# A change to a kernel

A Trainium2 kernel in raw Bass. Each change is traced through the code before it is run; then its result is given, and at the end why.

## The inputs

From the reference program:

~~~python
D_MODEL = 1024
BATCH = 1
SEQ = 512
DEPTH = 2
N_MIXERS = 2
N_RET_LAYERS = (DEPTH + 1) // 2
N_CONV_LAYERS = DEPTH // 2
RET_HEADS = 4
RET_DK = 256
RET_DV = 512
RET_QK = RET_HEADS * RET_DK
RET_V = RET_HEADS * RET_DV
RET_IN = 2 * RET_QK + 2 * RET_V
RET_CHUNK = 128
ROPE_BASE = 10000.0
CONV_WIDTH = 31
MOE_GROUPS = 4
MOE_EXPERTS_PER_GROUP = 8
MOE_EXPERTS = MOE_GROUPS * MOE_EXPERTS_PER_GROUP
MOE_TOPK = 2
MOE_FF = 512
MOE_BLOCK = 128
NORM_EPS = 1e-6
kernel_name = "hybrid_retention_conformer_hmoe"
_drawn_inputs = setup_inputs
def setup_inputs(seed: int = 0) -> dict:
    key = jax.random.key(seed)
    ks = iter(jax.random.split(key, 32))
    D = D_MODEL
    f32 = jnp.float32
    def nrm(shape, scale):
        return jax.random.normal(next(ks), shape, f32) * scale
    x = jax.random.normal(next(ks), (BATCH, SEQ, D), f32)
    offs = jax.random.randint(next(ks), (BATCH, 1), 0, 1024, dtype=jnp.int32)
    positions = (jnp.arange(SEQ, dtype=jnp.int32)[None, :] + offs).astype(jnp.int32)
    return {
        "x": x,
        "positions": positions,
        "norm_mix_g": 1.0 + nrm((DEPTH, D), 0.01),
        "norm_ffn_g": 1.0 + nrm((DEPTH, D), 0.01),
        "ret_w_in": nrm((N_RET_LAYERS, D, RET_IN), D ** -0.5),
        "ret_head_g": 1.0 + nrm((N_RET_LAYERS, RET_V), 0.01),
        "ret_w_out": nrm((N_RET_LAYERS, RET_V, D), RET_V ** -0.5),
        "conv_w_pw1": nrm((N_CONV_LAYERS, D, 2 * D), D ** -0.5),
        "conv_b_pw1": nrm((N_CONV_LAYERS, 2 * D), 0.01),
        "conv_w_dw": nrm((N_CONV_LAYERS, CONV_WIDTH, D), CONV_WIDTH ** -0.5),
        "conv_b_dw": nrm((N_CONV_LAYERS, D), 0.01),
        "conv_ln_g": 1.0 + nrm((N_CONV_LAYERS, D), 0.01),
        "conv_ln_b": nrm((N_CONV_LAYERS, D), 0.01),
        "conv_w_pw2": nrm((N_CONV_LAYERS, D, D), D ** -0.5),
        "conv_b_pw2": nrm((N_CONV_LAYERS, D), 0.01),
        "moe_w_rg": nrm((DEPTH, D, MOE_GROUPS), D ** -0.5),
        "moe_b_rg": nrm((DEPTH, MOE_GROUPS), 0.01),
        "moe_w_re": nrm((DEPTH, D, MOE_EXPERTS), D ** -0.5),
        "moe_b_re": nrm((DEPTH, MOE_EXPERTS), 0.01),
        "moe_w_gate": nrm((DEPTH, MOE_EXPERTS, D, MOE_FF), D ** -0.5),
        "moe_w_up": nrm((DEPTH, MOE_EXPERTS, D, MOE_FF), D ** -0.5),
        "moe_w_down": nrm((DEPTH, MOE_EXPERTS, MOE_FF, D), MOE_FF ** -0.5),
        "final_norm_g": 1.0 + nrm((D,), 0.01),
    }
def setup_inputs(seed=0):
    import zlib
    import numpy as np
    out = dict(_drawn_inputs(seed))
    spreads = {}
    factors = {'ret_head_g': 12.794,
     'conv_b_pw1': 3.908,
     'conv_b_dw': 3.539,
     'conv_ln_g': 33.315,
     'conv_ln_b': 32.31,
     'conv_b_pw2': 21.432,
     'moe_b_rg': 15.118,
     'final_norm_g': 32.057,
     'norm_ffn_g': 5.572,
     'moe_b_re': 4.593}
    for name, (base, spread) in spreads.items():
        noise = np.random.default_rng([zlib.crc32(name.encode()), seed]).standard_normal(out[name].shape)
        drawn = base * np.exp(spread * noise) if base else spread * noise
        out[name] = jnp.asarray(drawn.astype(out[name].dtype))
    for name, factor in factors.items():
        out[name] = (out[name] * factor).astype(out[name].dtype)
    return out
~~~

## The kernel

This version passes the check below. Parts that the changes do not touch are left out, as marked.

~~~python
from contextlib import ExitStack
import numpy as np
import concourse.bass as bass
from concourse import mybir
ALU = mybir.AluOpType
ACT = mybir.ActivationFunctionType
F32 = mybir.dt.float32
F32R = mybir.dt.float32r
I32 = mybir.dt.int32
U32 = mybir.dt.uint32
AX = mybir.AxisListType.X
P = 128
S = 512
D = 1024
NT = S // P
KT = D // P
HEADS, DK, DV = 4, 256, 512
QK, RV = HEADS * DK, HEADS * DV
WIDTH = 31
# ... lines 20 to 25 left out
BLK = 32
QW = D // 4
GRP = 8
NBLK = 72
# ... lines 30 to 33 left out
NWT = 4
TILES = 8
C_ID, C_TRI, C_ONE, C_IOTA, C_MOD = 0, 128, 256, 384, 456
C_INV, C_QOFF, C_REV4, C_REV32, C_A = 584, 585, 586, 590, 622
C_EYE, C_HALVES, NCONST = 630, 662, 698
G_MIX, G_FFN, G_HEAD, B_PW1, B_DW, LN_G, LN_B, W_DW = 0, 16, 32, 48, 64, 72, 80, 88
G_ROWS = W_DW + KT * WIDTH
NPAR = G_ROWS + NL * KT
# ... lines 42 to 44 left out
HELD = (15, 13)
# ... lines 46 to 52 left out
        self.eng, self.sem, self.n = eng, sem, 0
# ... lines 54 to 61 left out
def program(nc, x_in, pos_in, const_in, decay_in, par_in, w_qk, w_v, w_g, w_out, w_pw1, w_pw2, b_pw2,
            w_router, b_router, w_gu0, w_gu1, w_down, g_final, tok_in, out):
    with ExitStack() as ctx:
        def sb(name, shape, dt=F32):
            return ctx.enter_context(nc.sbuf_tensor(name, shape, dt))
        def sem(name):
            return ctx.enter_context(nc.semaphore(name))
# ... lines 69 to 72 left out
        ps = ctx.enter_context(nc.psum_tensor("ps", [P, 8, 512], F32))
# ... lines 74 to 78 left out
        area_a_at = next_tensor()
        area_a = sb("area_a", [P, 4096])
        area_b_at = next_tensor()
        area_b = sb("area_b", [P, KT * (S + PAD)])
        area_c_at = next_tensor()
        area_c = sb("area_c", [P, 6144])
        trig_at = next_tensor()
        trig = sb("trig", [P, 2, S])
        const = sb("const", [P, NCONST])
        par = sb("par", [P, NPAR])
        wr = sb("wr", [P, NL, KT, NG + NE])
        bias_2 = sb("bias_2", [P, D])
# ... lines 91 to 112 left out
        oT_hi = over("oT_hi", [P, NT, S], area_a_at, 2048)
        oT_lo = over("oT_lo", [P, NT, S], area_c_at, 2048)
# ... lines 115 to 121 left out
        ident = const[:, C_ID:C_ID + P]
        ones = const[:, C_ONE:C_ONE + P]
        eps = small[:, 0:1]
        ss = small[:, 4:8]
        rt = small[:, 8:12]
        rstd = small[:, 12:16]
        group_exp = small[:, 48:64]
        expert_exp = small[:, 16:20]
        ss_first, ss_bias = small[:, 41:45], small[:, 20:24]
# ... lines 131 to 137 stand in the diff
        sg = area_b[:, 2048:4096].rearrange("p (j s) -> p j s", j=NT)
        uT = area_b[:, :].rearrange("p (c s) -> p c s", c=KT)
        qT = area_c[:, 0:1024].rearrange("p (d s) -> p d s", d=2)
        kT = area_c[:, 1024:2048].rearrange("p (d s) -> p d s", d=2)
        tmp = area_c[:, 2048:4096].rearrange("p (d s) -> p d s", d=4)
        ang, turns, low, wrap = (tmp[:, n, :] for n in range(4))
        sin, cos = trig[:, 0, :], trig[:, 1, :]
        decay = area_c[:, 4096:6144].rearrange("p (h s) -> p h s", h=HEADS)
        z = area_c[:, 0:4096].rearrange("p (c s) -> p c s", c=KT)
# ... lines 147 to 167 left out
        gfin = bias_2[:, :]
# ... lines 169 to 171 left out
        const_loaded = sem("const_loaded")
        first_loaded = sem("first_loaded")
        decay_loaded = sem("decay_loaded")
        par_loaded = sem("par_loaded")
        router_loaded = sem("router_loaded")
        pos_loaded = sem("pos_loaded")
        gfin_loaded = sem("gfin_loaded")
        out_stored = sem("out_stored")
        dve_link = sem("dve_link")
        act_link = sem("act_link")
        root_ready = sem("root_ready")
        x_root_ready, x_scale_ready = sem("x_root_ready"), sem("x_scale_ready")
        xn_ready = sem("xn_ready")
        hT_mm = sem("hT_mm")
        hT_even = sem("hT_even")
        hT_odd = sem("hT_odd")
        hi_ready, lo_ready, tile_used = sem("hi_ready"), sem("lo_ready"), sem("tile_used")
        hThi_ready, hTlo_ready, oTlo_ready = sem("hThi_ready"), sem("hTlo_ready"), sem("oTlo_ready")
# ... lines 190 to 212 stand in the diff
            both(n) for n in ("slots_hot", "slots_spread", "tok_loaded", "slot_known", "tok_hot", "y_split", "y_rounded", "first_mm", "second_mm", "added"))
        gu_half = both("gu_half")
        hgT_ready, gu_mm, silu_ready, act_ready, aT_ready, y_mm = (
            both(n) for n in ("hgT_ready", "gu_mm", "silu_ready", "act_ready", "aT_ready", "y_mm"))
# ... lines 217 to 221 left out
        in_conv = [32, 32, 16, 16, 0, 0, 0, 0, 0]
        ret_tiles = HEADS * 4 * TILES
        pw1_tiles = 4 * TILES
        def diagonal(c, n):
# ... lines 226 to 232 stand in the diff
            def load_slot(s, w):
                sp.dma_start(places[s], w).then_inc(slot_loaded[s], 16)
            qk_all, v_all, g_all, o_all = (w.rearrange("h p c -> (h p) c") for w in (w_qk, w_v, w_g, w_out))
            sp.dma_start(const[:, :], const_in).then_inc(const_loaded, 16)
            for i in range(NT):
                sp.dma_start(x[:, i, :], x_in[i * P:(i + 1) * P, :]).then_inc(x_loaded[i], 16)
            sp.dma_start(ring[:, 0, 0:1024], w_qk[0, :, 0:1024]).then_inc(first_loaded, 16)
            sp.dma_start(ring[:, 0, 1024:SLOT], w_qk[0, :, 1024:SLOT]).then_inc(slot_loaded[0], 16)
            sp.dma_start(area_b[:, 0:S].bitcast(I32), pos_in.partition_broadcast(P)).then_inc(pos_loaded, 16)
            load_slot(1, w_v[0])
# ... lines 243 to 249 stand in the diff
            with sp.Fori(1, HEADS) as h:
                sp.wait_ge(lo_ready, 4 * TILES * h - 3 * TILES)
                load_slot(0, qk_all[bass.ds(h * P, P), :])
                sp.wait_ge(lo_ready, 4 * TILES * h - 2 * TILES)
                load_slot(1, v_all[bass.ds(h * P, P), :])
                sp.wait_ge(lo_ready, 4 * TILES * h - TILES)
                load_slot(2, g_all[bass.ds(h * P, P), :])
                sp.wait_ge(lo_ready, 4 * TILES * h)
                load_slot(3, o_all[bass.ds(h * P, P), :])
            def first_experts(l, tiles):
                sources = [(w_gu0, 0), (w_gu1, 0), (w_down, 0), (w_gu0, 1), (w_gu1, 1), (w_down, 1)]
                for s, (w, e) in enumerate(sources):
                    if s < 4:
                        sp.wait_ge(lo_ready, tiles[s])
                    elif s == 4:
                        sp.wait_ge(tile_used, NWT + tiles[4])
                    load_slot(s, w[l, e])
            first_experts(0, [ret_tiles - n * TILES for n in (3, 2, 1, 0, 0)])
            for l in range(NL):
# ... lines 269 to 272 left out
                    load_slot(6, w_gu0[l, 2])
                    load_slot(7, w_gu1[l, 2])
                sp.wait_ge(logitT_mm[l], 1)
                load_slot(8, w_down[l, 2])
# ... lines 277 to 284 stand in the diff
                        upto = sp.value_load(cum[0:1, bass.ds(DEPTH * turn + (n - 2), 1)], min_val=1, max_val=NBLK - 1)
                        e = DEPTH * turn + n
                        sp.wait_ge(gu_half[l], upto)
                        load_slot(s_gu0, gu0_l[bass.ds(e * P, P), :])
                        sp.wait_ge(gu_mm[l], upto)
                        load_slot(s_gu1, gu1_l[bass.ds(e * P, P), :])
                        sp.wait_ge(y_mm[l], upto)
                        load_slot(s_down, down_l[bass.ds(e * P, P), :])
# ... lines 293 to 310 left out
                if l == 0:
                    for n in range(2):
                        sp.wait_ge(lo_ready, ret_tiles + (n + 1) * TILES)
                        load_slot(n, w_pw2[n])
                    split = ret_tiles + pw1_tiles
                    sp.wait_ge(lo_ready, split)
# ... lines 317 to 360 left out
        def _(act):
# ... lines 362 to 371 left out
            def norm_hi(n, m, gain, tiles=range(KT)):
                for k in tiles:
                    act.wait_ge(hT_mm, KT * n + k + 1)
                    nc.scalar.activation(hT_hi[:, k, :], ps[:, k, :], ACT.Copy,
                                         scale=par[:, gain + k:gain + k + 1]).then_inc(hThi_ready, 1)
            def first_half(added, count):
                for i in range(NT):
                    act.wait_ge(added, count + i + 1)
                    link.sent(nc.scalar.activation(area_a[:, i * 512:(i + 1) * 512], x[:, i, 0:512], ACT.Square,
                                                   accum_out=ss_first[:, i:i + 1]))
                link.wait()
                link.done(nc.scalar.activation(ss_bias, ss_first, ACT.Identity, bias=eps, scale=1.0 / D))
            def turned_x(n, added, count):
                def turned(k):
# ... lines 386 to 391 left out
                def root(i):
                    nc.scalar.activation(rt[:, i:i + 1], ss[:, i:i + 1], ACT.Sqrt, bias=ss_bias[:, i:i + 1],
                                         scale=1.0 / D).then_inc(root_ready, 1)
# ... lines 395 to 407 left out
            def expert_norm(l):
                nc.scalar.activation(small[:, 40:41], small[:, 0:1], ACT.Exp)
                act.wait_ge(rstd_ready[l], 1)
# ... lines 411 to 413 left out
            def expert_blocks(l):
                act.wait_ge(exp_arg[l], 1)
                nc.scalar.activation(group_exp, group_exp, ACT.Exp).then_inc(exp_ready[l], 1)
                act.wait_ge(exp_arg[l], 2)
                nc.scalar.activation(expert_exp, expert_exp, ACT.Exp).then_inc(exp_ready[l], 1)
                act.wait_ge(slots_hot[l], 1)
                nc.scalar.copy(slot_hot_r[:, :, :].rearrange("p j (g s) -> p j g s", g=4),
                               hgT[:, :, :].unsqueeze(2).to_broadcast([P, 8, 4, BLK])).then_inc(slots_spread[l], 1)
                act.wait_ge(cum_ready[l], 1)
                total = act.value_load(cum[0:1, NE:NE + 1], min_val=NE, max_val=NBLK - 1)
                act.wait_ge(idx_ready[l], 1)
                with act.Fori(0, total) as t:
                    act.wait_ge(gu_mm[l], t + 1)
                    nc.scalar.activation(sg_e[:, :], ps[:, 2, 0:P], ACT.Silu).then_inc(silu_ready[l], 1)
                    act.wait_ge(y_mm[l], t + 1)
                    act.wait_ge(second_mm[l], t + 1)
                    nc.scalar.activation(y_hi[:, :], ps[:, 3, P:P + QW], ACT.Copy,
                                         scale=slots[:, bass.ds(t + NBLK, 1)]).then_inc(y_rounded[l], 1)
            act.dma_start(par[:, :], par_in).then_inc(par_loaded, 16)
            act.wait_ge(pad_zero, 1)
            nc.scalar.activation(small[:, 40:41], small[:, 0:1], ACT.Copy, scale=small[:, 1:2])
# ... lines 435 to 441 stand in the diff
                if h == 0:
                    act.wait_ge(first_loaded, 16)
                    split(0, 0, 1)
                    norm_hi(0, 0, G_MIX, range(2, 3))
                    split(0, 1, 2)
                    norm_hi(0, 0, G_MIX, range(3, KT))
                    act.wait_ge(slot_loaded[0], 16)
                    split(0, 2, NWT)
# ... lines 450 to 452 left out
                if h == 0:
                    for i in range(NT):
                        act.wait_ge(x_loaded[i], 16)
                        link.sent(nc.scalar.activation(xn[:, i, :], x[:, i, :], ACT.Square,
                                                       accum_out=x_ss[:, i:i + 1]))
                    act.wait_ge(pad_zero, 1)
                    link.wait()
                    nc.scalar.activation(x_rt, x_ss, ACT.Sqrt, bias=eps, scale=1.0 / D).then_inc(x_root_ready, 1)
# ... lines 461 to 465 left out
                split(1, 0, TILES)
                act.wait_ge(slot_loaded[2], 16 * h + 16)
                split(2, 0, NWT)
                act.wait_ge(tile_used, 4 * TILES * h + (2 * TILES + NWT))
                if h == 0:
                    act.wait_ge(x_scale_ready, 1)
                for i in range(NT):
                    nc.scalar.activation(v[:, i, :], ps[:, B + i, :], ACT.Copy, scale=x_rstd2[:, i:i + 1]) \
                        .then_inc(v_ready, 1)
# ... lines 475 to 496 stand in the diff
            expert_blocks(0)
            def split_conv(first, last):
                for n in range(first, last):
                    if n % TILES == 0:
                        s = n // TILES % 4
                        act.wait_ge(slot_loaded[s], expert_base(1, s) - in_conv[s] + (16 if n < pw1_tiles else 32))
                    split_hi(ret_tiles + n, n % NWT, n // TILES % 4, tile_column(False, n % TILES))
            split_conv(0, 2)
            nc.scalar.activation(small[:, 40:41], small[:, 0:1], ACT.Sqrt)
# ... lines 506 to 510 left out
            for j in range(4):
                split_conv((j + 1) * TILES, (j + 1) * TILES + NWT)
                act.wait_ge(tile_used, ret_tiles + (j + 1) * TILES + NWT)
                for c in (2 * j, 2 * j + 1):
                    if c >= 2:
                        act.wait_ge(u_ready, c - 1)
                    nc.scalar.activation(sig[:, c % 2, :], ps[:, 4 * (j % 2) + 2 + c % 2, :], ACT.Sigmoid,
                                         bias=par[:, B_PW1 + KT + c:B_PW1 + KT + c + 1]).then_inc(sig_ready, 1)
# ... lines 519 to 521 left out
            for c in range(4):
                nc.scalar.activation(z[:, c, :], ps[:, c, :], ACT.Identity,
                                     bias=par[:, B_DW + c:B_DW + c + 1]).then_inc(z_ready, 1)
            act.wait_ge(half_mm, 1)
            nc.scalar.copy(sums, ps[:, 0, :]).then_inc(half_ready, 1)
            act.wait_ge(shift_mm, 1)
            nc.scalar.activation(shift, ps[:, 1, :], ACT.Copy, scale=-2.0 / (BLK * D)).then_inc(shift_ready, 1)
            for c in range(4):
                act.wait_ge(shifted, c + 1)
                nc.scalar.activation(z_squares[:, c, :], z[:, c, :], ACT.Square).then_inc(squared, 1)
            act.wait_ge(conv_mm, 2)
            for c in (4, 5):
                nc.scalar.activation(z[:, c, :], ps[:, c, :], ACT.Identity,
                                     bias=par[:, B_DW + c:B_DW + c + 1]).then_inc(z_ready, 1)
# ... lines 536 to 542 left out
            nc.scalar.activation(mean.rearrange("p (g s) -> p g s", g=4), ps[:, 4:8, 0:P], ACT.Copy,
                                 scale=1.0 / BLK).then_inc(mean_ready, 1)
            for k in range(KT):
                act.wait_ge(zn_ready, k + 1)
                nc.scalar.activation(z[:, k, :], z[:, k, :], ACT.Silu, bias=par[:, LN_B + k:LN_B + k + 1],
                                     scale=par[:, LN_G + k:LN_G + k + 1]).then_inc(zh_ready, 1)
# ... lines 549 to 559 left out
        def _(pe):
# ... lines 561 to 583 left out
            def product(number, bank, weights_stand, operand=None, begin=True, last=True, tiles=range(TILES),
                        split=None, turned=None, done=None):
                tokens = operand or (hT_hi, hT_lo)
                for k in tiles:
                    w = (w_hi[:, k % NWT, :], w_lo[:, k % NWT, :])
                    pe.wait_ge(lo_ready, number(k) + 1)
                    if split is not None:
                        pe.wait_ge(hThi_ready, split[0] + k + 1)
                        pe.wait_ge(hTlo_ready, split[0] + k + 1)
                    if turned is not None:
                        pe.wait_ge(oT_ready, turned + (k + 1))
                        pe.wait_ge(oTlo_ready, turned + (k + 1))
                    row = k % 4 if operand else k
                    for m in range(4):
                        if split is not None and k == tiles[0] and 0 < m < split[1]:
                            pe.wait_ge(hTlo_ready, split[0] + m + 1)
                        cols = slice(m * P, (m + 1) * P)
                        start, stop = begin and k == tiles[0], last and k == tiles[-1]
                        if weights_stand:
                            ins = three(ps[:, bank + m, :], [t[:, cols] for t in w], [t[:, row, :] for t in tokens],
                                        start, stop)
                        else:
                            ins = three(ps[:, bank + m, :], [t[:, row, cols] for t in tokens], w, start, stop)
                        if done is not None and k == tiles[-1] and m < 3:
                            ins.then_inc(done, 1)
                    ins.then_inc(tile_used, 1)
# ... lines 610 to 650 left out
            def put_rows(half, bank, done):
                for i in range(2):
                    cols = slice((2 * half + i) * P, (2 * half + i + 1) * P)
                    for n, part in enumerate((y_hi, y_lo)):
                        for g in range(4):
                            rows = slice(32 * g, 32 * g + 32)
                            last = nc.tensor.matmul(ps[:, bank + g, i * QW:(i + 1) * QW], slot_tok[rows, cols],
                                                    part[rows, :], start=(i == 0 and n == 0), stop=(i == 1 and n == 1),
                                                    tile_position=(32 * g, 0))
                last.then_inc(done, 1)
            def one_block(l, t, turn, s_gu0, s_gu1, s_down):
# ... lines 662 to 664 left out
                for n, (s, done) in enumerate(((s_gu0, gu_half), (s_gu1, gu_mm))):
                    pe.wait_ge(slot_loaded[s], 16 * turn + (expert_base(l, s) + 16))
                    for k in range(KT // 2):
                        for g in range(4):
                            last = nc.tensor.matmul(ps[32 * g:32 * g + 32, 2, 0:256], hgT[:, n * (KT // 2) + k, :],
                                                    gate_up[n][:, k, :, g * P:(g + 1) * P],
                                                    start=(n == 0 and k == 0), stop=(n == 1 and k == KT // 2 - 1),
                                                    tile_position=(0, 32 * g))
# ... lines 673 to 712 left out
            pe.sem_inc(tile_used, NWT)
            pe.wait_ge(const_loaded, 16)
            for i in range(NT):
                pe.wait_ge(x_loaded[i], 16)
                for k in range(KT):
                    last = nc.tensor.transpose(ps[:, k, i * P:(i + 1) * P], x[:, i, k * P:(k + 1) * P], ident)
                    if i == NT - 1:
# ... lines 720 to 763 stand in the diff
            pe.wait_ge(combined, 2)
            stay_awake(0, 1)
            pe.wait_ge(combined, NT)
            turn_norm(2)
            for j in range(4):
                if j >= 2:
                    pe.wait_ge(u_ready, 2 * j - 2)
                product(lambda k: ret_tiles + j * TILES + k, 4 * (j % 2), True, split=(KT, 4))
            def sum_channels(bank, tiles, first, begin, end):
# ... lines 773 to 791 left out
            for m in range(ROUNDS):
                pe.wait_ge(u_ready, (6, 8)[m])
                for n in range(WIDTH - HELD[m]):
                    if m == 1 and n == 5:
                        pe.wait_ge(z_ready, 4)
# ... lines 797 to 847 left out
        def _(dve):
# ... lines 849 to 906 left out
            def route(l):
# ... lines 908 to 987 left out
                dve.wait_ge(idx_mm[l], 1)
# ... lines 989 to 998 left out
                V.sem_inc(idx_ready[l], 1)
# ... lines 1000 to 1003 left out
            def expert_blocks(l, n):
                total = dve.value_load(cum[0:1, NE:NE + 1], min_val=NE, max_val=NBLK - 1)
                with dve.Fori(0, total) as t:
# ... lines 1007 to 1018 left out
                    add_tile(3, 4).then_inc(added[l], 1)
                    dve.wait_ge(y_rounded[l], t + 1)
                    V.scalar_tensor_tensor(out=y_lo[:, :], in0=ps[:, 3, P:P + QW],
# ... lines 1022 to 1028 stand in the diff
                    dve.wait_ge(added[l], 4 * total + (i + 1))
                    add_tile(i, 4 if i > 1 else 0).then_inc(combined, 1)
                    if i > 1:
                        scale_norm(n, [i - 2])
# ... lines 1033 to 1037 left out
            V.sem_inc(x_added, 4)
            norm_lo(0, 0, G_MIX, range(KT // 2, KT))
            V.sem_inc(x_added, 4)
# ... lines 1041 to 1045 left out
            link.done(V.tensor_scalar(turns, turns, ROUND, None, ALU.subtract))
            for n, part in enumerate(TURN):
                link.done(V.scalar_tensor_tensor(out=ang, in0=turns, scalar=-part, in1=ang, op0=ALU.mult, op1=ALU.add))
            V.tensor_scalar(sin, ang, PI, -PI, ALU.min, ALU.max).then_inc(trig_arg, 1)
            link.done(V.tensor_scalar(low, ang, TWO_PI / 4, None, ALU.add))
            link.done(V.tensor_scalar(wrap, low, PI, -TWO_PI, ALU.is_gt, ALU.mult))
            link.done(V.tensor_tensor(low, low, wrap, ALU.add))
            V.tensor_scalar(cos, low, PI, -PI, ALU.min, ALU.max).then_inc(trig_arg, 1)
            dve.wait_ge(x_root_ready, 1)
# ... lines 1055 to 1114 stand in the diff
            for n, lot in ((0, range(KT)), (DIAGS, range(4, KT))):
                for c in lot:
                    at = W_DW + c * WIDTH + HELD[c // 4] + n
                    many = min(DIAGS, WIDTH - HELD[c // 4] - n)
                    dst = diag_more[:, c::KT, :][:, 0:many, :] if n else diag[:, c, 0:many, :]
                    V.tensor_tensor(dst, const[:, C_EYE:C_EYE + BLK].unsqueeze(1).to_broadcast([P, many, BLK]),
                                    par[:, at:at + many].unsqueeze(2).to_broadcast([P, many, BLK]),
                                    ALU.mult).then_inc(diag_ready, 1)
            link.wait()
            def glu(j):
                for c in (2 * j, 2 * j + 1):
                    dve.wait_ge(sig_ready, c + 1)
                    V.scalar_tensor_tensor(out=uT[:, c, PAD:PAD + S], in0=ps[:, 4 * (j % 2) + c % 2, :],
                                           scalar=par[:, B_PW1 + c:B_PW1 + c + 1], in1=sig[:, c % 2, :],
                                           op0=ALU.add, op1=ALU.mult).then_inc(u_ready, 1)
            glu(0)
            taps = steps = 0
            for m in range(ROUNDS):
                for pair in range(2):
                    if m == 1:
                        dve.wait_ge(u_ready, 6 + 2 * pair)
                    last = [0, 0]
                    for k in range(HELD[m]):
                        if m == 1 and pair == 1 and k == 8:
                            dve.wait_ge(shift_ready, 1)
                            for c in range(4):
                                V.tensor_tensor(z[:, c, :], z[:, c, :], shift, ALU.add).then_inc(shifted, 1)
                        for c in (2 * pair, 2 * pair + 1):
# ... lines 1143 to 1145 left out
                            if steps in (1, 1 + 2 * HELD[0]):
                                dve.wait_ge(u_ready, 2 + 2 * pair)
                            at = W_DW + (4 * m + c) * WIDTH + k
# ... lines 1149 to 1233 left out
    decay = np.zeros((HEADS, P, S), np.float64)
    for h in range(HEADS):
        decay[h] = np.where(gap >= 0, (1.0 - 2.0 ** (-5.0 - h)) ** np.maximum(gap, 0), 0.0) * DK ** -0.5
# ... lines 1237 to 1241 left out
    const, decay = shape_constants()
# ... lines 1243 to 1249 left out
    par = np.concatenate([columns(a["norm_mix_g"]), columns(a["norm_ffn_g"]), columns(a["ret_head_g"]),
                          columns(a["conv_b_pw1"]), columns(crossed(a["conv_b_dw"])),
                          columns(crossed(a["conv_ln_g"])), columns(crossed(a["conv_ln_b"])), taps,
                          strips(a["norm_ffn_g"])], axis=1)
# ... lines 1254 to 1283 left out
~~~

## The check

Each version is built for the chip and then run in the instruction-level simulator with its race detector on. The run must end, and the outputs must be finite and agree with the reference within bounds. A version can fail by a data race, a semaphore race, a deadlock, NaN or inf, wrong values, a read of memory that it has not written, or a refusal by the build. The simulator fills memory that was never written with NaN and refuses most reads of bytes that still belong to an earlier tile. The race detector takes semaphore waits and drains, with what follows from them, as order. Queue order serves between TensorE's matmuls and transposes, except in the row-tile case below; on another engine it does not order a compute instruction's write after an earlier compute instruction's read, whatever the distance. It also counts as data races, when nothing orders them, two engines on one PSUM bank and 32-partition quadrant, reads included; two matmuls from different row tiles of one tiling mode into one bank and quadrant; and two Pool instructions in which different Q7 cores both read or both write the same 16 partitions, the cores being counted from each operand's start partition. A wait on an engine's compute instruction covers its earlier compute instructions. Most reads of SBUF or PSUM bytes last written under another tensor's name are refused, padding included.

## Change 1, to the kernel above

~~~diff
--- before.py
+++ after.py
@@ -131,7 +131,9 @@
         x_rstd, x_rstd2, x_eps, x_ss, x_rt = (small[:, n:n + 4] for n in range(20, 40, 4))
         xn = area_a[:, :].rearrange("p (i d) -> p i d", i=NT)
         sT = area_a[:, 0:2048].rearrange("p (j s) -> p j s", j=NT)
-        squares = area_a[:, 2048:4096].rearrange("p (f s) -> p f s", f=NT)
+        squares = area_c[:, 0:2048].rearrange("p (f s) -> p f s", f=NT)
+        square_sums = area_c[:, 0:S]
+        x_rstd_rows = bias_2[:, 0:S]
         diag = area_a[:, :].rearrange("p (c n i) -> p c n i", c=KT, n=DIAGS)
         diag_more = trig[:, :, :].rearrange("p a (m i) -> p (a m) i", i=BLK)
         v = area_b[:, 0:2048].rearrange("p (j s) -> p j s", j=NT)
@@ -190,23 +192,26 @@
         combined = sem("combined")
         trig_arg = sem("trig_arg")
         trig_ready = sem("trig_ready")
-        sc_mm, pv_mm, tr_mm = (sem(n) for n in ("sc_mm", "pv_mm", "tr_mm"))
+        sc_mm, pv_mm = (sem(n) for n in ("sc_mm", "pv_mm"))
         rot_ready, sT_ready, on_ready, x_added = (
             sem(n) for n in ("rot_ready", "sT_ready", "on_ready", "x_added"))
         v_ready, sg_ready, oroot_ready, oT_ready = (
             sem(n) for n in ("v_ready", "sg_ready", "oroot_ready", "oT_ready"))
-        act_head, dve_head, dve_norm = sem("act_head"), sem("dve_head"), sem("dve_norm")
+        dve_head, dve_norm = sem("dve_head"), sem("dve_norm")
+        rstd_spread, rows_mm, rows_copied = sem("rstd_spread"), sem("rows_mm"), sem("rows_copied")
+        g_scaled, o_squared, sums_o, sums_copied, sums_turned, o_var = (
+            sem(n) for n in ("g_scaled", "o_squared", "sums_o", "sums_copied", "sums_turned", "o_var"))
         diag_ready, held_ready, conv_mm, zv_ready, half_mm, half_ready, shift_mm, shift_ready, shifted, squared_v, sums_mm, mean_known, mean_ready, scale_known, scale_mm = (
             sem(n) for n in ("diag_ready", "held_ready", "conv_mm", "zv_ready", "half_mm", "half_ready", "shift_mm", "shift_ready", "shifted", "squared_v", "sums_mm", "mean_known", "mean_ready", "scale_known", "scale_mm"))
-        sig_ready, u_ready, z_ready, mean_mm, centred, squared, var_ready, var_mm, lnroot_ready, zn_ready, \
+        sig_ready, u_ready, z_ready, mean_mm, centred, squared, var_ready, lnroot_ready, zn_ready, \
             zh_ready, pw2_mm, x2_added, pad_zero, dve_conv = (
-                sem(n) for n in ("sig_ready", "u_ready", "z_ready", "mean_mm", "centred", "squared", "var_ready", "var_mm",
+                sem(n) for n in ("sig_ready", "u_ready", "z_ready", "mean_mm", "centred", "squared", "var_ready",
                                  "lnroot_ready", "zn_ready", "zh_ready", "pw2_mm", "x2_added", "pad_zero",
                                  "dve_conv"))
         def both(name):
             return sems(name, NL)
-        wts_ready, rstd_ready, logitT_ready, logitT_mm, logit_mm, exp_arg, exp_ready, onehot_ready, rank_mm, cum_ready, spread_ready, idx_mm, idx_ready = (
-            both(n) for n in ("wts_ready", "rstd_ready", "logitT_ready", "logitT_mm", "logit_mm", "exp_arg", "exp_ready", "onehot_ready", "rank_mm", "cum_ready",
+        rstd_ready, logitT_ready, logitT_mm, logit_mm, exp_arg, exp_ready, onehot_ready, rank_mm, cum_ready, spread_ready, idx_mm, idx_ready = (
+            both(n) for n in ("rstd_ready", "logitT_ready", "logitT_mm", "logit_mm", "exp_arg", "exp_ready", "onehot_ready", "rank_mm", "cum_ready",
                               "spread_ready", "idx_mm", "idx_ready"))
         hot_step, rows_known, pick_mm, staged = (both(n) for n in ("hot_step", "rows_known", "pick_mm", "staged"))
         slots_hot, slots_spread, tok_loaded, slot_known, tok_hot, y_split, y_rounded, first_mm, second_mm, added = (
@@ -226,7 +231,7 @@
             return diag[:, c, n, :] if n < DIAGS else diag_more[:, (n - DIAGS) * KT + c, :]
         def tile_column(output, k):
             return (k % 4) * D + (k // 4) * 512 if output else k * 512
-        banks_of = [(0, 4), (4, 0)]
+        A, B = 0, 4
         block = ctx.enter_context(nc.Block())
         @block.sync
         def _(sp):
@@ -243,7 +248,6 @@
             sp.dma_start(decay[:, :, :], decay_in.rearrange("h p s -> p h s")).then_inc(decay_loaded, 16)
             load_slot(2, w_g[0])
             sp.dma_start(wr[:, :, :, :], w_router).then_inc(router_loaded, 16)
-            sp.dma_start(bias_2[:, :], b_pw2.partition_broadcast(P)).then_inc(router_loaded, 16)
             sp.dma_start(bias_r[:, :, :].rearrange("p l e -> p (l e)"), b_router.partition_broadcast(P)) \
                 .then_inc(router_loaded, 16)
             load_slot(3, w_out[0])
@@ -277,8 +281,7 @@
                 sp.wait_ge(cum_ready[l], 1)
                 sp.wait_ge(idx_mm[l], 1)
                 sp.dma_start(tok_number, tok_in.partition_broadcast(P)).then_inc(tok_loaded[l], 16)
-                if l == 1:
-                    sp.dma_start(gfin, g_final.partition_broadcast(P)).then_inc(gfin_loaded, 16)
+                sp.dma_start(bias_2[:, :], (g_final if l else b_pw2).partition_broadcast(P)).then_inc(gfin_loaded, 16)
                 with sp.Fori(1, LOOPED // DEPTH) as turn:
                     for n in range(DEPTH):
                         s_gu0, s_gu1, s_down = slots_of[n]
@@ -435,7 +438,6 @@
             act.wait_ge(par_loaded, 16)
             norm_hi(0, 0, G_MIX, range(0, 2))
             for h in range(HEADS):
-                A, B = banks_of[h % 2]
                 def split(s, first, last):
                     for k in range(first, last):
                         split_hi(4 * TILES * h + (s * TILES + k), k % NWT, s, tile_column(s == 3, k))
@@ -475,22 +477,21 @@
                 split(2, NWT, TILES)
                 act.wait_ge(slot_loaded[3], 16 * h + 16)
                 split(3, 0, NWT)
-                act.wait_ge(tile_used, 4 * TILES * h + (3 * TILES + NWT))
-                for i in range(NT):
-                    nc.scalar.activation(sg[:, i, :], ps[:, A + i, :], ACT.Silu, scale=x_rstd[:, i:i + 1]) \
-                        .then_inc(sg_ready, 1)
-                for i in range(NT):
-                    act.wait_ge(pv_mm, 4 * h + (i + 1))
-                    nc.scalar.activation(squares[:, i, :], ps[:, B + i, :], ACT.Square,
-                                         accum_out=ss[:, i:i + 1]).then_inc(act_head, 1)
-                    act.wait_ge(act_head, 4 * h + (i + 1))
-                    nc.scalar.activation(rt[:, i:i + 1], ss[:, i:i + 1], ACT.Sqrt, bias=x_eps[:, i:i + 1],
-                                         scale=1.0 / DV).then_inc(oroot_ready, 1)
                 for f in range(NT):
-                    act.wait_ge(tr_mm, 4 * h + (f + 1))
-                    nc.scalar.activation(oT_hi[:, f, :], ps[:, A + f, :], ACT.Copy,
-                                         scale=par[:, 4 * h + G_HEAD + f:4 * h + G_HEAD + f + 1]).then_inc(oT_ready, 1)
-                split(3, NWT, TILES)
+                    act.wait_ge(g_scaled, 4 * h + (f + 1))
+                    nc.scalar.activation(sg[:, f, :], sg[:, f, :], ACT.Silu).then_inc(sg_ready, 1)
+                for f in range(NT):
+                    act.wait_ge(pv_mm, 4 * h + (f + 1))
+                    nc.scalar.activation(squares[:, f, :], ps[:, B + f, :], ACT.Square).then_inc(o_squared, 1)
+                    act.wait_ge(on_ready, 4 * h + (f + 1))
+                    nc.scalar.copy(oT_hi[:, f, :], sg[:, f, :]).then_inc(oT_ready, 1)
+                split(3, NWT, NWT + 1)
+                act.wait_ge(sums_o, h + 1)
+                nc.scalar.copy(square_sums, ps[:, B, :]).then_inc(sums_copied, 1)
+                split(3, NWT + 1, NWT + 3)
+                act.wait_ge(o_var, h + 1)
+                nc.scalar.activation(rt, ss, ACT.Sqrt).then_inc(oroot_ready, 1)
+                split(3, NWT + 3, TILES)
             first_half(x_added, 8 * HEADS)
             turned_x(1, x_added, 8 * HEADS + 4)
             expert_norm(0)
@@ -720,44 +721,56 @@
                         last.then_inc(hT_mm, 1)
             pe.wait_ge(hTlo_ready, 1)
             stay_awake(0, 3)
-            with pe.Fori(0, HEADS // 2) as pair:
-                for odd in range(2):
-                    h, A, B = 2 * pair + odd, *banks_of[odd]
-                    def tile(s):
-                        return lambda k: 4 * TILES * h + (s * TILES + k)
-                    pe.wait_ge(x_added, 8 * h + 4)
-                    product(tile(0), A, True, split=(0, 4))
-                    pe.wait_ge(x_added, 8 * h + 8)
-                    product(tile(1), B, False)
-                    pe.wait_ge(rot_ready, 4 * h + 4)
-                    product(tile(2), A, False, last=False, tiles=range(TILES // 2))
+            for h in range(HEADS):
+                def tile(s):
+                    return lambda k: 4 * TILES * h + (s * TILES + k)
+                pe.wait_ge(x_added, 8 * h + 4)
+                if h == 0:
+                    product(tile(0), A, True, split=(0, 4), last=False, tiles=range(TILES - 1))
+                    pe.wait_ge(x_added, 8)
+                    pe.wait_ge(rstd_spread, NT)
+                    nc.tensor.matmul(ps[:, B + 3, :], ones, sg[:, 0, :], start=True, stop=True).then_inc(rows_mm, 1)
+                    product(tile(0), A, True, split=(0, 0), begin=False, tiles=range(TILES - 1, TILES))
+                    pe.wait_ge(rows_copied, 1)
+                else:
+                    product(tile(0), A, True)
+                pe.wait_ge(x_added, 8 * h + 8)
+                product(tile(1), B, False)
+                pe.wait_ge(rot_ready, 4 * h + 4)
+                product(tile(2), A, True, last=False, tiles=range(TILES // 2))
+                for j in range(NT):
+                    pe.wait_ge(v_ready, 4 * h + (j + 1))
+                    for d in range(2):
+                        last = nc.tensor.matmul(ps[:, B + j, 0:S - j * P], kT[:, d, j * P:(j + 1) * P],
+                                                qT[:, d, j * P:S], start=(d == 0), stop=(d == 1))
+                    last.then_inc(sc_mm, 1)
+                product(tile(2), A, True, begin=False, tiles=range(TILES // 2, TILES))
+                pe.wait_ge(sT_ready, 4 * h + 4)
+                for f in range(NT):
                     for j in range(NT):
-                        pe.wait_ge(v_ready, 4 * h + (j + 1))
-                        for d in range(2):
-                            last = nc.tensor.matmul(ps[:, B + j, 0:S - j * P], kT[:, d, j * P:(j + 1) * P],
-                                                    qT[:, d, j * P:S], start=(d == 0), stop=(d == 1))
-                        last.then_inc(sc_mm, 1)
-                    product(tile(2), A, False, begin=False, tiles=range(TILES // 2, TILES))
-                    pe.wait_ge(sT_ready, 4 * h + 4)
-                    for i in range(NT):
-                        for j in range(i + 1):
-                            last = nc.tensor.matmul(ps[:, B + i, :], sT[:, j, i * P:(i + 1) * P], v[:, j, :],
-                                                    start=(j == 0), stop=(j == i))
-                        last.then_inc(pv_mm, 1)
-                    for i in range(NT):
-                        pe.wait_ge(on_ready, 4 * h + (i + 1))
-                        if i == 0:
-                            pe.wait_ge(sg_ready, 4 * h + 4)
-                        for f in range(NT):
-                            last = nc.tensor.transpose(ps[:, A + f, i * P:(i + 1) * P], sg[:, i, f * P:(f + 1) * P],
-                                                       ident)
-                            if i == NT - 1:
-                                last.then_inc(tr_mm, 1)
-                    for n, at in enumerate((B, A)):
-                        if n:
-                            pe.wait_ge(oTlo_ready, 4 * h + 4)
-                        product(tile(3), at, False, operand=(oT_hi, oT_lo), tiles=range(4 * n, 4 * n + 4),
-                                turned=(4 * h if n == 0 else None))
+                        last = nc.tensor.matmul(ps[:, B + f, j * P:S], v[:, j, f * P:(f + 1) * P], sT[:, j, j * P:S],
+                                                start=(j == 0), stop=(j == NT - 1))
+                    last.then_inc(pv_mm, 1)
+                pe.wait_ge(g_scaled, 4 * h + 4)
+                gated = (oT_hi, oT_lo)
+                product(tile(3), A, False, operand=gated, tiles=range(0, 1), turned=4 * h, last=False)
+                pe.wait_ge(o_squared, 4 * h + 4)
+                pe.wait_ge(on_ready, 4 * h + 1)
+                for f in range(NT):
+                    last = nc.tensor.matmul(ps[32 * f:32 * f + 32, B, :], ones[:, 0:BLK], squares[:, f, :], start=True,
+                                            stop=True, tile_position=(0, 32 * f))
+                last.then_inc(sums_o, 1)
+                product(tile(3), A, False, operand=gated, tiles=range(1, 3), turned=4 * h, begin=False, last=False)
+                pe.wait_ge(sums_copied, h + 1)
+                pe.wait_ge(on_ready, 4 * h + 2)
+                for i in range(NT):
+                    last = nc.tensor.matmul(ps[:, B + 1, i:i + 1], square_sums[:, i * P:(i + 1) * P],
+                                            const[:, C_EYE:C_EYE + 1], start=True, stop=True)
+                last.then_inc(sums_turned, 1)
+                product(tile(3), A, False, operand=gated, tiles=range(3, 4), turned=4 * h, begin=False)
+                pe.wait_ge(on_ready, 4 * h + 4)
+                pe.wait_ge(o_var, h + 1)
+                product(tile(3), B, False, operand=gated, tiles=range(4, 8))
             turn_x(x_added, 8 * HEADS + 8)
             route(0)
             experts(0)
@@ -1022,7 +1035,7 @@
                                            scalar=slots[:, bass.ds(t + NBLK, 1)], in1=y_hi[:, :].bitcast(F32),
                                            op0=ALU.mult, op1=ALU.subtract).then_inc(y_split[l], 1)
                 if l == 1:
-                    dve.wait_ge(gfin_loaded, 16)
+                    dve.wait_ge(gfin_loaded, 32)
                 for i in range(NT):
                     if i % 2 == 0:
                         dve.wait_ge(second_mm[l] if i else first_mm[l], total + 1)
@@ -1055,60 +1068,77 @@
             link.done(V.reciprocal(x_rstd, x_rt))
             V.tensor_scalar(x_eps, x_ss, EPS / D, EPS * EPS, ALU.mult, ALU.add)
             V.tensor_tensor(x_rstd2, x_rstd, x_rstd, ALU.mult).then_inc(x_scale_ready, 1)
+            for i in range(NT):
+                V.tensor_scalar(sg[:, 0, i * P:(i + 1) * P], ident, x_rstd[:, i:i + 1], None, ALU.mult) \
+                    .then_inc(rstd_spread, 1)
+            dve.wait_ge(rows_mm, 1)
+            V.tensor_copy(x_rstd_rows, ps[:, B + 3, :]).then_inc(rows_copied, 1)
             link.sent(V.tensor_copy(coef_r[:, 0, :], const[:, C_A:C_A + 8]))
             for n, at in enumerate((C_TRI, C_ONE)):
                 link.sent(V.tensor_copy(counting[:, n, :], const[:, at:at + P]))
-            dve.wait_ge(router_loaded, 48)
+            dve.wait_ge(router_loaded, 32)
             for l in range(NL):
                 gains = par[:, G_FFN + KT * l:G_FFN + KT * (l + 1)].unsqueeze(2).to_broadcast([P, KT, NG + NE])
                 link.done(V.tensor_tensor(wr[:, l], wr[:, l], gains, ALU.mult))
             dve.wait_ge(trig_ready, 1)
             dve.wait_ge(decay_loaded, 16)
-            with dve.Fori(0, HEADS // 2) as pair:
-                for odd in range(2):
-                    h, A, B = 2 * pair + odd, *banks_of[odd]
-                    for n, dst in enumerate((qT, kT)):
-                        lo, hi = ps[:, A + 2 * n, :], ps[:, A + 2 * n + 1, :]
-                        if n == 0:
-                            dve.wait_ge(tile_used, 4 * TILES * h + (TILES + NWT))
-                        if n == 1:
-                            dve.wait_ge(rot_ready, 4 * h + 2)
-                        V.tensor_tensor(tmp[:, 0, :], lo, cos, ALU.mult)
-                        V.tensor_tensor(tmp[:, 1, :], hi, sin, ALU.mult)
-                        V.tensor_tensor(tmp[:, 2, :], lo, sin, ALU.mult)
-                        V.tensor_tensor(tmp[:, 3, :], hi, cos, ALU.mult).then_inc(dve_head, 1)
-                        dve.wait_ge(dve_head, 2 * h + (n + 1))
-                        V.tensor_tensor(dst[:, 0, :], tmp[:, 0, :], tmp[:, 1, :], ALU.subtract).then_inc(rot_ready, 1)
-                        V.tensor_tensor(dst[:, 1, :], tmp[:, 2, :], tmp[:, 3, :], ALU.add).then_inc(rot_ready, 1)
-                    for j in range(NT):
-                        dve.wait_ge(sc_mm, 4 * h + (j + 1))
-                        V.tensor_tensor(sT[:, j, j * P:S], ps[:, B + j, 0:S - j * P],
-                                        decay[:, bass.ds(h, 1), 0:S - j * P].rearrange("p a s -> p (a s)"),
-                                        ALU.mult).then_inc(sT_ready, 1)
-                    for i in range(NT):
-                        dve.wait_ge(oroot_ready, 4 * h + (i + 1))
-                        V.reciprocal(rstd[:, i:i + 1], rt[:, i:i + 1]).then_inc(dve_norm, 1)
-                        dve.wait_ge(dve_norm, 4 * h + (i + 1))
-                        dve.wait_ge(sg_ready, 4 * h + (i + 1))
-                        V.scalar_tensor_tensor(out=sg[:, i, :], in0=ps[:, B + i, :], scalar=rstd[:, i:i + 1],
-                                               in1=sg[:, i, :], op0=ALU.mult, op1=ALU.mult).then_inc(on_ready, 1)
-                    for f in range(NT):
-                        dve.wait_ge(oT_ready, 4 * h + (f + 1))
-                        V.scalar_tensor_tensor(out=oT_lo[:, f, :], in0=ps[:, A + f, :],
-                                               scalar=par[:, bass.ds(4 * h + (G_HEAD + f), 1)],
-                                               in1=oT_hi[:, f, :].bitcast(F32), op0=ALU.mult, op1=ALU.subtract) \
-                            .then_inc(oTlo_ready, 1)
-                    for m in range(8):
-                        i, n = m % 4, m // 4
-                        if i == 0:
-                            dve.wait_ge(tile_used, 4 * TILES * h + (3 * TILES + 4 * (n + 1) + NWT))
-                        V.tensor_tensor(x[:, i, n * 512:(n + 1) * 512], x[:, i, n * 512:(n + 1) * 512], ps[:, (A if n else B) + i, :],
-                                        ALU.add).then_inc(x_added, 1)
+            dve.wait_ge(rows_copied, 1)
+            with dve.Fori(0, HEADS) as h:
+                for n, dst in enumerate((qT, kT)):
+                    lo, hi = ps[:, A + 2 * n, :], ps[:, A + 2 * n + 1, :]
+                    if n == 0:
+                        dve.wait_ge(tile_used, 4 * TILES * h + (TILES + NWT))
+                    if n == 1:
+                        dve.wait_ge(rot_ready, 4 * h + 2)
+                    V.tensor_tensor(tmp[:, 0, :], lo, cos, ALU.mult)
+                    V.tensor_tensor(tmp[:, 1, :], hi, sin, ALU.mult)
+                    V.tensor_tensor(tmp[:, 2, :], lo, sin, ALU.mult)
+                    V.tensor_tensor(tmp[:, 3, :], hi, cos, ALU.mult).then_inc(dve_head, 1)
+                    dve.wait_ge(dve_head, 2 * h + (n + 1))
+                    V.tensor_tensor(dst[:, 0, :], tmp[:, 0, :], tmp[:, 1, :], ALU.subtract).then_inc(rot_ready, 1)
+                    V.tensor_tensor(dst[:, 1, :], tmp[:, 2, :], tmp[:, 3, :], ALU.add).then_inc(rot_ready, 1)
+                for j in range(NT):
+                    dve.wait_ge(sc_mm, 4 * h + (j + 1))
+                    V.tensor_tensor(sT[:, j, j * P:S], ps[:, B + j, 0:S - j * P],
+                                    decay[:, bass.ds(h, 1), 0:S - j * P].rearrange("p a s -> p (a s)"),
+                                    ALU.mult).then_inc(sT_ready, 1)
+                dve.wait_ge(tile_used, 4 * TILES * h + (3 * TILES + NWT))
+                for f in range(NT):
+                    V.tensor_tensor(sg[:, f, :], ps[:, A + f, :], x_rstd_rows, ALU.mult).then_inc(g_scaled, 1)
+                def gate_head(f):
+                    dve.wait_ge(o_squared, 4 * h + (f + 1))
+                    dve.wait_ge(sg_ready, 4 * h + (f + 1))
+                    V.scalar_tensor_tensor(out=sg[:, f, :], in0=ps[:, B + f, :],
+                                           scalar=par[:, bass.ds(4 * h + (G_HEAD + f), 1)], in1=sg[:, f, :],
+                                           op0=ALU.mult, op1=ALU.mult).then_inc(on_ready, 1)
+                def gated_lo(f):
+                    dve.wait_ge(oT_ready, 4 * h + (f + 1))
+                    V.tensor_tensor(oT_lo[:, f, :], sg[:, f, :], oT_hi[:, f, :].bitcast(F32), ALU.subtract) \
+                        .then_inc(oTlo_ready, 1)
+                gate_head(0)
+                for f in range(NT):
+                    if f + 1 < NT:
+                        gate_head(f + 1)
+                    gated_lo(f)
+                dve.wait_ge(sums_turned, h + 1)
+                V.scalar_tensor_tensor(out=ss, in0=ps[:, B + 1, 0:NT], scalar=1.0 / DV, in1=x_eps, op0=ALU.mult,
+                                       op1=ALU.add).then_inc(o_var, 1)
+                dve.wait_ge(oroot_ready, h + 1)
+                V.reciprocal(rstd, rt).then_inc(dve_norm, 1)
+                dve.wait_ge(dve_norm, h + 1)
+                for m in range(8):
+                    i, n = m % 4, m // 4
+                    if i == 0:
+                        dve.wait_ge(tile_used, 4 * TILES * h + (3 * TILES + 4 * (n + 1) + NWT))
+                    V.scalar_tensor_tensor(out=x[:, i, n * 512:(n + 1) * 512], in0=ps[:, (B if n else A) + i, :],
+                                           scalar=rstd[:, i:i + 1], in1=x[:, i, n * 512:(n + 1) * 512],
+                                           op0=ALU.mult, op1=ALU.add).then_inc(x_added, 1)
             dve.wait_ge(x_added, 8 * HEADS + 8)
             turned_x(1)
             route(0)
             expert_blocks(0, 2)
             norm_lo(2, 1, G_MIX + KT)
+            dve.wait_ge(gfin_loaded, 16)
             for i in range(NT):
                 link.sent(V.tensor_tensor(x[:, i, :], x[:, i, :], bias_2[:, :], ALU.add))
             link.sent(V.memset(uT[:, :, 0:PAD], 0.0))
~~~

### Trace

**Step 1. The hunks.**
- `squares` moves to `area_c[0:2048]`, the columns of `qT` and `kT`. New: `square_sums` (`area_c[0:512]`), `x_rstd_rows` (`bias_2[0:512]`).
- Semaphores: `tr_mm`, `act_head`, `var_mm`, `wts_ready` go; nine new ones come.
- `A, B = 0, 4` for every head.
- The early `bias_2` load goes, so `router_loaded` ends at 32.
- `bias_2` loads after `idx_mm[l]` on `gfin_loaded` (16, then 32).
- ScalarE: no bank swap; Silu in place on `sg`, Square of bank B+f, `oT_hi` copied from `sg`, `square_sums`, Sqrt.
- TensorE: heads unrolled; `rows_mm` into bank 7; gate and PV products turned; sums into banks 4 and 5.
- VectorE: `gfin_loaded` 32; `rstd_spread`, `x_rstd_rows`, new head loop, `gfin_loaded` 16.

**Step 2. The `bias_2` loads.** Two printed DMAs remain on `router_loaded`, which matches 32. The l=0 load overwrites `x_rstd_rows`. It follows `idx_mm[0]`, in the routing, and TensorE reaches `route(0)` after `pe.wait_ge(g_scaled, 16)`, which covers the last read. The l=1 load follows `idx_mm[1]`, downstream of `u_ready`, which VectorE raises after the bias add. The wait for 16 therefore meets only the first load.

**Step 3. `rstd_spread` writes `sg[:, 0, :]`**, `area_b[2048:2560]`. The positions sit at `area_b[0:512]`, disjoint. The read of `x_rstd` follows `link.done(V.reciprocal(x_rstd, x_rt))`. `ones`ᵀ·`sg[:, 0, :]` puts `x_rstd` of token s in column s of every partition, [128, 512] fp32, one bank. TensorE waits `rstd_spread` ≥ 4.

**Step 4. Bank 7 at head 0.** Is bank 7 free of the norm readers? The first product has `split=(0, 4)` and k = 0..6, so it waits `hThi_ready` up to 7. The k=7 copy of ScalarE out of bank 7 raises 8. TensorE waits `x_added` ≥ 8, raised by `V.sem_inc(x_added, 4)` after `norm_lo(..., range(KT // 2, KT))`. The body of `norm_lo` is left out. `rstd_spread` ≥ 4 is an engine increment issued after `norm_lo`, so it covers VectorE's reads. It descends from `x_root_ready`, the ScalarE Sqrt printed after `norm_hi(0, 0, G_MIX, range(3, KT))`; that covers the ScalarE read of bank 7. `pe.wait_ge(rows_copied, 1)` then holds the V product off bank 7.

**Step 5. Can head 0 lock?** TensorE stops after tile 6 until `rstd_spread` = 4, which needs `x_root_ready`. With `tile_used` starting at 4, seven tiles give 11. The ScalarE lines 450 to 452 and `split_hi` are left out; four weight buffers let splits up to number 10 proceed. The Sqrt is printed before `split(1, 0, TILES)`, so no printed wait closes a cycle.

**Step 6. Banks across heads.** Bank A takes the output halves, added by m = 0..3. `x_added` reads 8 before head 0, so those adds give 8h+12 = 8(h+1)+4, the wait before the next `tile(0)` into A. For h=0 it is 12, for h=3 36. Adds m = 4..7 from B give 8(h+1)+8, the wait before `tile(1)`. Both agree with the swapped banks `(B if n else A)`.

**Step 7. Gate.** `tile(2)` into A follows `rot_ready` 4h+4. VectorE waits `tile_used` ≥ 32h+28 (28, 60, 92, 124): 24 tiles plus 4. Its write of `sg` follows the earlier reads: for h=0 the `rows_mm` wait; later its own `dve_norm` and `rot_ready` waits, with ScalarE's copies covered by `oT_ready`. Silu waits `g_scaled`; `gate_head` waits `sg_ready`; the copy waits `on_ready`; `gated_lo` waits `oT_ready`. `tile(3)` into A waits `g_scaled` 4h+4.

**Step 8. PV product.** Bank B+f, j=0 writes columns 0:512 with `start`, j=1..3 write 128:512, 256:512, 384:512. The Trainium skill, PSUM — Partial Sum Buffer, states that a matmul without the first flag adds where the bit is set; j=0 set all 512. Only `sT[:, j, j*P:S]` is read, exactly what VectorE wrote. `sT_ready` 4h+4 frees banks 4..7.

**Step 9. Bank B+f readers.** ScalarE squares it after `pv_mm`; `gate_head(f)` waits `o_squared` f+1, so the two engines take turns. Square f+1 is on another bank.

**Step 10. `squares` over `qT`, `kT`.** The write follows `pv_mm`, which covers the earlier score matmuls. The next head's rotary writes follow `tile_used` 32(h+1)+12, later TensorE work than both sums. `oT_lo` at 2048 onward overlays `tmp`, whose reads are covered through `rot_ready` and `sc_mm`. `oT_hi` at `area_a` 2048 onward is clear of `sT`.

**Step 11. Sums.** After `o_squared` 4h+4 and `on_ready` 4h+1, four column tiles write quadrant f of bank 4, each with `start`. All use row tile 0, and the quadrants are disjoint; `one_block` prints the same `tile_position=(0, 32 * g)` form, and each output starts at partition 32f as required. `square_sums` overwrites `squares[:, 0, :]` after `sums_o`, on the last matmul, with matmuls completing in program order. The turn writes `ps[:, 5, i]` after `on_ready` 4h+2 frees bank 5. Four `start=True` writes clear bits only, and nothing accumulates. `C_EYE` serves as a 32-wide diagonal per quadrant in the `diag` lines, so column 0 picks partitions 0, 32, 64, 96 and adds the four sums; its definition is left out.

**Step 12. `ss`, `rt`, `rstd`.** `ss` follows `sums_turned`; Sqrt follows `o_var`; the reciprocal follows `oroot_ready`; the adds follow `dve_norm`. The next `ss` write follows `oroot_ready` of the head before. The next Sqrt follows the next `o_var`, after `dve_norm`. The last product into banks 4..7 waits `on_ready` 4h+4 and `o_var`, and `sums_copied` was waited earlier.

**Step 13. A cycle in the output stage?** Splits 24..27 come first. Tile 24 needs `oT_ready` 1, from `on_ready` 1, from Square 0. `gate_head(f+1)` needs Square f+1, which ScalarE issues after copy f, which needs `on_ready` f+1, already raised. Split 28 needs tile 24 used; tile 24 precedes `sums_o`. Splits 29 and 30 need tiles 25 and 26, issued before the `sums_copied` wait. `o_var` needs `sums_turned`, `gated_lo(3)` and `oT_ready` 4, all earlier. Split 31 needs tile 27, which precedes the `o_var` wait. VectorE's adds wait 32h+32 and 32h+36, reached at tiles 27 and 31. Every wait is met.

**Step 14. Values.** The head scale is per token, so applying `rstd[:, i]` after the output product is the same linear map. `x_eps` and `1/DV` enter as before. The gate has tokens on the free axis and takes `x_rstd_rows` before Silu. `G_HEAD` is per feature, now on partitions. Each VectorE instruction has at most one PSUM input.

**Step 15. Weighing.** No printed line gives a fault. The riskiest new access is the `rows_mm` write into bank 7, closed by `pe.wait_ge(rstd_spread, NT)`, followed by the `squares` overlay, closed by `pv_mm`. The unseen parts include `split_hi`, `three` and the overlay dtypes. The forecast is a pass.

Verdict before the run: it passes the check (chance of passing: 66 in 100).

### Result

The version passed the check. It also gave the right result on a Trainium2 chip.

## Why change 1 passed

A near version failed with a data race:

~~~text
PsumBankConflict: PSUM bank conflict (core 0): DVE READ(ps) and the earlier Activation READ(ps) both use PSUM bank 4, partitions 0-31, and nothing orders them: the earlier instruction is Activation instruction #53 and engine DVE is only synchronized with Activation instructions through #49.
Prior Instruction I-843 : ACT Activation wait:S[pv_mm]>=1 out=[dt.float32@area_c_set:[[6144, 128], [1, 512]]] in=[dt.float32@ps_set+2048:[[4096, 128], [1, 512]], 0, 1, 0] func=ActivationFunctionType.Square  update:S[o_squared]++1
[cut]
~~~

From that version to this one:

~~~diff
--- before.py
+++ after.py
@@ -1107,5 +1107,5 @@
                     V.tensor_tensor(sg[:, f, :], ps[:, A + f, :], x_rstd_rows, ALU.mult).then_inc(g_scaled, 1)
                 def gate_head(f):
-                    dve.wait_ge(pv_mm, 4 * h + (f + 1))
+                    dve.wait_ge(o_squared, 4 * h + (f + 1))
                     dve.wait_ge(sg_ready, 4 * h + (f + 1))
                     V.scalar_tensor_tensor(out=sg[:, f, :], in0=ps[:, B + f, :],
~~~

The fragile place is bank `B + f` after the PV product. Two engines read it: ScalarE in `nc.scalar.activation(squares[:, f, :], ps[:, B + f, :], ACT.Square)` and VectorE in `gate_head(f)`. The rule comes from the message and from the Trainium skill, PSUM — Partial Sum Buffer: two engines may not use one bank and quadrant unordered, reads included.

The line that holds it is `dve.wait_ge(o_squared, 4 * h + (f + 1))`. The Square raises `o_squared` on completion and itself waits for `pv_mm`, so one wait orders VectorE after the matmuls and after ScalarE's read.

The near version waited on `pv_mm` there, which releases both readers together. The message names I-843, the Square with `S[pv_mm]>=1`, reading `ps_set+2048`; 2048 / 512 is bank 4, so h = 0, f = 0. The VectorE read is cut from the message and is likely `gate_head(0)`. Its other wait, `sg_ready` ≥ 1, covers only the first Silu, likely #49; three more Silus make the Square #53.

The skill reports status 1004 and mostly wrong read data for such a pair on trn2; no run of the near version on a chip is shown. This version gave the right result on the chip.

The trace in hindsight. Step 9 decided the case: "`gate_head(f)` waits `o_squared` f+1, so the two engines take turns" names the very line the near version lacked. Step 15 ranked the `rows_mm` write and the `squares` overlay as riskiest, above this bank pair.

Steps 5 and 13 rested on the left-out `split_hi` for which tile each split needs, step 5 also on the left-out ScalarE lines before the Sqrt. Step 4 passed over the unseen `norm_lo`, step 10 relied on the unseen `over`, and step 11 inferred the layout of `C_EYE`. The finished run, with values agreeing, settles these doubts, along with those on `three` and the overlay dtypes.

To carry over. When a change leaves ScalarE and VectorE both reading one PSUM result, check that the second reader waits on the first reader's completion semaphore, because a shared wait on the matmul lets both reach the same bank and quadrant together.
